# A change to a kernel

A Trainium2 kernel in Tile. Each change is traced through the code before it is run; then its result is given, and at the end why.

## The inputs

From the reference program:

~~~python
D_MODEL = 2048
BATCH = 1
SEQ = 512
DEPTH = 2
MEM_TOKENS = 256
EPS = 1e-6
ROPE_THETA = 10000.0
Q_BLOCK = 128
MLA_HEADS = D_MODEL // 256
QK_NOPE_DIM = 128
QK_ROPE_DIM = 64
QK_HEAD_DIM = QK_NOPE_DIM + QK_ROPE_DIM
V_HEAD_DIM = 128
Q_LORA_RANK = D_MODEL // 4
KV_LORA_RANK = D_MODEL // 8
MLA_WIDTH = MLA_HEADS * V_HEAD_DIM
CONV_WIDTH = D_MODEL // 4
CONV_K = 3
MEM_HEADS = 4
MEM_HEAD_DIM = D_MODEL // 16
MEM_WIDTH = MEM_HEADS * MEM_HEAD_DIM
MIX_WIDTH = MLA_WIDTH + CONV_WIDTH + MEM_WIDTH
IN_SPLITS = (Q_LORA_RANK, KV_LORA_RANK, QK_ROPE_DIM, CONV_WIDTH, CONV_WIDTH, CONV_WIDTH, MEM_WIDTH, MIX_WIDTH)
IN_COLS = Q_LORA_RANK + KV_LORA_RANK + QK_ROPE_DIM + 3 * CONV_WIDTH + MEM_WIDTH + MIX_WIDTH
kernel_name = "hybrid_mla_shortconv_memory_encoder"
_drawn_inputs = setup_inputs
def setup_inputs(seed: int = 0) -> dict:
    key = jax.random.key(seed)
    ks = jax.random.split(key, 16)
    f32 = jnp.float32
    def w(k, shape, fan_in):
        return jax.random.normal(k, shape, f32) * (fan_in ** -0.5)
    def gain(k, shape):
        return 1.0 + 0.02 * jax.random.normal(k, shape, f32)
    x = jax.random.normal(ks[0], (BATCH, SEQ, D_MODEL), f32)
    mem = jax.random.normal(ks[1], (BATCH, MEM_TOKENS, D_MODEL), f32)
    offset = jax.random.randint(ks[2], (BATCH, 1), 0, 4096, dtype=jnp.int32)
    positions = (offset + jnp.arange(SEQ, dtype=jnp.int32)[None, :]).astype(jnp.int32)
    return {
        "x": x,
        "mem": mem,
        "positions": positions,
        "pre_norm_g": gain(ks[3], (DEPTH, D_MODEL)),
        "w_in": w(ks[4], (DEPTH, D_MODEL, IN_COLS), D_MODEL),
        "q_norm_g": gain(ks[5], (DEPTH, Q_LORA_RANK)),
        "w_uq": w(ks[6], (DEPTH, Q_LORA_RANK, MLA_HEADS * QK_HEAD_DIM), Q_LORA_RANK),
        "kv_norm_g": gain(ks[7], (DEPTH, KV_LORA_RANK)),
        "w_ukv": w(ks[8], (DEPTH, KV_LORA_RANK, MLA_HEADS * (QK_NOPE_DIM + V_HEAD_DIM)), KV_LORA_RANK),
        "conv_w": w(ks[9], (DEPTH, CONV_K, CONV_WIDTH), CONV_K),
        "mem_norm_g": gain(ks[10], (DEPTH, D_MODEL)),
        "w_mk": w(ks[11], (DEPTH, D_MODEL, MEM_WIDTH), D_MODEL),
        "w_mv": w(ks[12], (DEPTH, D_MODEL, MEM_WIDTH), D_MODEL),
        "w_o": w(ks[13], (DEPTH, MIX_WIDTH, D_MODEL), MIX_WIDTH),
        "post_norm_g": gain(ks[14], (DEPTH, D_MODEL)),
    }
def setup_inputs(seed=0):
    import zlib
    import numpy as np
    out = dict(_drawn_inputs(seed))
    spreads = {}
    factors = {'q_norm_g': 8.0, 'kv_norm_g': 8.0, 'mem_norm_g': 8.0}
    for name, (base, spread) in spreads.items():
        noise = np.random.default_rng([zlib.crc32(name.encode()), seed]).standard_normal(out[name].shape)
        drawn = base * np.exp(spread * noise) if base else spread * noise
        out[name] = __import__('jax').numpy.asarray(drawn.astype(out[name].dtype))
    for name, factor in factors.items():
        out[name] = (out[name] * factor).astype(out[name].dtype)
    return out
~~~

## The kernel

This version passes the check below. Parts that the changes do not touch are left out, as marked.

~~~python
import concourse.bass as bass
import concourse.tile as tile
from concourse import mybir
from concourse.masks import make_identity
F32 = mybir.dt.float32
F32R = mybir.dt.float32r
I32 = mybir.dt.int32
AF = mybir.ActivationFunctionType
ALU = mybir.AluOpType
AX = mybir.AxisListType
P = 128
D = 2048
S = 512
KT = D // P
NT = S // P
MT = 256
HEADS = 8
NOPE = 128
ROPE = 64
HALF = ROPE // 2
QR_ = 512
KVR = 256
EPS = 1e-6
O_Q, O_KV, O_PE = 0, 512, 768
O_GB, O_GC, O_XI, O_QM, O_G = 832, 1344, 1856, 2368, 2880
SC_MLA = 192 ** -0.5
SC_MEM = 128 ** -0.5
# ... lines 28 to 37 left out
    rest = 1 / (2 * pi)
    parts = []
    for _ in range(n):
# ... lines 41 to 56 left out
    def add(self, fn, descs=()):
        self.steps.append((list(descs), fn))
    def run(self, wraw, whi, wlo):
        nc = self.nc
        seq = [d for descs, _ in self.steps for d in descs]
# ... lines 62 to 66 left out
                t = wraw.tile([P, 1024], F32, tag="wr", name=f"wr{c}")
# ... lines 68 to 85 left out
                    hi = whi.tile([P, 1024], F32R, tag="wh", name=f"wh{c}")
# ... lines 87 to 111 left out
def encoder(tc, x, mem, positions, pre_norm_g, w_in, q_norm_g, w_uq, kv_norm_g, w_ukv, conv_w,
# ... lines 113 to 115 left out
    depth = w_in.shape[0]
    pr = Program(nc, tc)
    es = ExitStack()
    def pool(name, bufs=1, **kw):
        return tc.tile_pool(name=name, bufs=bufs, reuse_waits="tile", **kw)
    const = es.enter_context(pool("const"))
    stat = es.enter_context(pool("stat", bufs=4))
    wraw = es.enter_context(pool("wraw", bufs=3))
    whi = es.enter_context(pool("whi", bufs=2))
    wlo = es.enter_context(pool("wlo", bufs=2))
    hpool = es.enter_context(pool("h"))
    big = es.enter_context(pool("big", bufs=4))
    mkv = es.enter_context(pool("mkv"))
    psA = es.enter_context(tc.tile_pool(name="psA", bufs=4, space=bass.MemoryType.PSUM))
    psS = es.enter_context(tc.tile_pool(name="psS", bufs=2, space=bass.MemoryType.PSUM))
    psM = es.enter_context(tc.tile_pool(name="psM", bufs=2, space=bass.MemoryType.PSUM))
    dram = es.enter_context(tc.tile_pool(name="dram", bufs=1, space=bass.MemoryType.DRAM))
    G = {}
    n_id = [0]
# ... lines 135 to 140 stand in the diff
        return psS.tile([P, w], dt, tag="sc", name=nm("sc"))
    def pms(w=512, dt=F32):
        return psM.tile([P, w], dt, tag="ms", name=nm("ms"))
    def small(w=1, tag="st"):
        return stat.tile([P, w], F32, tag=tag, name=nm("st"))
    def mm3(ps, a, b, first, last):
        (ah, al), (bh, bl) = a, b
        nc.tensor.matmul(ps, ah, bh, start=first, stop=False)
        nc.tensor.matmul(ps, ah, bl, start=False, stop=False)
        nc.tensor.matmul(ps, al, bh, start=False, stop=last)
    def split_to(hi, lo, src):
        nc.scalar.copy(hi, src)
        nc.vector.tensor_tensor(lo, src, hi.bitcast(F32), op=ALU.subtract)
    def rsqrt_mean(ssq, n, w=1):
        ms = small(w, "ms")
        nc.gpsimd.tensor_scalar(ms, ssq, 1.0 / n, EPS, op0=ALU.mult, op1=ALU.add)
        r = small(w, "r")
        nc.gpsimd.tensor_tensor(r, ms, G["mhalf"][:, :w], op=ALU.pow)
        return r
    def row(t, src):
        nc.scalar.dma_start(t, src.partition_broadcast(P))
    def setup():
        ident = const.tile([P, P], F32, name="ident")
# ... lines 164 to 168 left out
        ones = const.tile([P, P], F32, name="ones")
        nc.gpsimd.memset(ones, 1.0)
        G.update(ident=ident, identr=identr, mhalf=mhalf, ones=ones)
    def tables():
        pool_ = G["ap"]
        n = NT * HALF
        scr = pool_.tile([P, 6, n], F32, tag="KH", name="ropescr")
# ... lines 176 to 198 left out
        for shift, dst in ((0.0, None), (0.25, cos2)):
            src = tot
            if shift:
                nc.vector.tensor_scalar_add(q, tot, shift)
                src = q
# ... lines 204 to 216 left out
        G.update(cos2=cos2, sin2=sin2)
    def open_pool(key, name):
        def f():
            cm = pool(name)
            G[key + "_cm"] = cm
            G[key] = cm.__enter__()
        return f
    def close_pool(key):
        def f():
            G.pop(key + "_cm").__exit__(None, None, None)
            G.pop(key)
        return f
    def mem_begin():
        bp = G["bp"]
        G["mH"] = bp.tile([P, KT, MT], F32R, tag="mH", name=nm("mH"))
        G["mL"] = bp.tile([P, KT, MT], F32R, tag="mL", name=nm("mL"))
    def mem_chunk(l, c):
        def f():
            bp = G["bp"]
            cs = slice(c * 512, (c + 1) * 512)
            raw = bp.tile([P, 2, 512], F32, tag="hs", name=nm("mraw"), bufs=2)
            nc.scalar.dma_start(raw, mem[0].rearrange("(t p) c -> p t c", p=P)[:, :, cs])
            g = bp.tile([P, 512], F32, tag="mg", name=nm("mg"), bufs=2)
            row(g, mem_norm_g[l, cs])
            if l == 0:
                if c == 0:
                    G["mssq"] = const.tile([P, 2, 4], F32, name="mssq")
                for t in range(2):
# ... lines 245 to 250 stand in the diff
                    for t in range(2):
                        nc.tensor.transpose(ps[:, (2 * j + t) * P:(2 * j + t + 1) * P],
# ... lines 253 to 259 stand in the diff
        ms = const.tile([P, 2], F32, name="mms")
# ... lines 261 to 274 stand in the diff
        return Chunk(w[kp * 256:(kp + 1) * 256, col:col + n].rearrange("(a p) c -> p a c", p=P), **kw)
    def mem_proj(l):
        def kstep(pair, kg):
            def f(ch):
                hi, lo = (a.rearrange("p (j c) -> p j c", j=4) for a in ch)
                if kg == 0:
                    G[f"ma{pair}"] = [acc(), acc()]
                a = G[f"ma{pair}"]
                for i in range(2):
                    for j in range(4):
                        kt = 4 * kg + j
                        mm3(a[i][:, :MT],
                            (hi[:, j, i * P:(i + 1) * P], lo[:, j, i * P:(i + 1) * P]),
                            (G["mH"][:, kt, :], G["mL"][:, kt, :]), kt == 0, kt == KT - 1)
                if kg == 3:
                    if pair == 0:
                        G["mkf"] = mkv.tile([P, 4, MT], F32, tag="mkf", name=nm("mkf"))
                    for i in range(2):
                        nc.vector.tensor_tensor(G["mkf"][:, 2 * pair + i, :], a[i][:, :MT], G["rrow"], op=ALU.mult)
            return f
        def vstep(kp):
            def f(ch):
                hi, lo = (a.rearrange("p (j c) -> p j c", j=2) for a in ch)
                if kp == 0:
                    G["ma0"] = [acc(), acc()]
                a = G["ma0"]
                for t in range(2):
                    for j in range(2):
                        kt = 2 * kp + j
                        sl = slice(t * P, (t + 1) * P)
                        mm3(a[t], (G["mH"][:, kt, sl], G["mL"][:, kt, sl]),
                            (hi[:, j, :], lo[:, j, :]), kt == 0, kt == KT - 1)
                if kp == 7:
                    G["mvf"] = mkv.tile([P, 2, 512], F32, tag="mvf", name=nm("mvf"))
                    for t in range(2):
                        nc.scalar.activation(G["mvf"][:, t, :], a[t], AF.Copy, scale=G["rm"][:, t:t + 1])
            return f
        steps = []
        for kg in range(4):
            for pair in range(2):
                steps.append(([pair_desc(w_mk[l], pair * 256, kg)], kstep(pair, kg)))
        for kp in range(8):
            steps.append(([row_desc(w_mv[l], 0, kp)], vstep(kp)))
        return steps
    def alloc_h():
        G["h"] = [(hpool.tile([P, 4, S], F32R, tag=f"hH{g}", name=nm("hH")),
                   hpool.tile([P, 4, S], F32R, tag=f"hL{g}", name=nm("hL"))) for g in range(4)]
    def norm_tile(t, xt, l):
        bp = G["bp"]
        n = bp.tile([P, D], F32, tag="hs", name=nm("hs"), bufs=2)
        ssq = small()
        nc.scalar.activation(n, xt, AF.Square, accum_out=ssq)
# ... lines 327 to 329 left out
    def transpose_tile(t, n):
        for q in range(4):
            ps = pms()
            for j in range(4):
                kt = 4 * q + j
                nc.tensor.transpose(ps[:, j * P:(j + 1) * P], n[:, kt * P:(kt + 1) * P], G["ident"])
            p3 = ps.rearrange("p (j c) -> p j c", j=4)
            split_to(G["h"][q][0][:, :, t * P:(t + 1) * P], G["h"][q][1][:, :, t * P:(t + 1) * P], p3)
    def load_g1(l):
        def f():
            G["g1row"] = G["bp"].tile([P, D], F32, tag="g1", name=nm("g1row"))
            row(G["g1row"], pre_norm_g[l])
        return f
    def first_norm(t):
        def f():
            xt = G["bp"].tile([P, D], F32, tag="x", name=nm("x"), bufs=2)
            nc.scalar.dma_start(xt, x[0, t * P:(t + 1) * P, :])
            G[f"hs{t}"] = norm_tile(t, xt, 0)
        return f
    def first_trans(t):
        return lambda: transpose_tile(t, G.pop(f"hs{t}"))
    def hs_kt(kt, sl=slice(None)):
# ... lines 352 to 358 stand in the diff
                    G["la"] = [acc() for _ in range(NT)]
                for t in range(NT):
                    for j in range(2):
# ... lines 362 to 397 stand in the diff
            nc.vector.tensor_tensor(m1, kp, G["cos2"], op=ALU.mult)
# ... lines 399 to 463 stand in the diff
                    nc.vector.tensor_tensor(m1[:, :, s, :], q4[:, :, s, :],
                                            cos[:, s:s + 1, :].broadcast_to([P, 4, HALF]), op=ALU.mult)
# ... lines 466 to 481 stand in the diff
        kdesc = Chunk(w_ukv[l].rearrange("(a p) c -> p a c", p=P)[:, :, pair * 512:(pair + 1) * 512])
        def fq(i):
            def g(*ch):
                ap = G["ap"]
                if ch:
                    G["qw"] = ch[0]
                    G["Q"] = tuple(ap.tile([P, 2, S], F32R, tag=tg, name=nm(tg)) for tg in ("QH", "QL"))
                hi, lo = (a[:, i * 512:(i + 1) * 512].rearrange("p (j c) -> p j c", j=4) for a in G["qw"])
                cH, cL = G["cq"]
                ps = psc()
                for j in range(4):
                    mm3(ps, (hi[:, j, :], lo[:, j, :]), (cH[:, j, :], cL[:, j, :]), j == 0, j == 3)
                split_to(G["Q"][0][:, i, :], G["Q"][1][:, i, :], ps)
            return g
        def fk(i):
            def g(*ch):
                ap = G["ap"]
                if ch:
                    G["kw"] = tuple(a.rearrange("p (j c) -> p j c", j=2) for a in ch[0])
                    G["K"] = tuple(ap.tile([P, 2, S], F32R, tag=tg, name=nm(tg)) for tg in ("KH", "KL"))
                hi, lo = G["kw"]
                cH, cL = G["ckv"]
                ps = psc()
                for j in range(2):
                    mm3(ps, (hi[:, j, i * 256:i * 256 + P], lo[:, j, i * 256:i * 256 + P]),
                        (cH[:, j, :], cL[:, j, :]), j == 0, j == 1)
                split_to(G["K"][0][:, i, :], G["K"][1][:, i, :], ps)
            return g
        def fv(b):
            def g():
                ap = G["ap"]
                if b == 0:
                    G["V"] = tuple(ap.tile([P, NT, 256], F32R, tag=tg, name=nm(tg)) for tg in ("VH", "VL"))
                hi, lo = (a.rearrange("p j (h c) -> p j h c", h=2)[:, :, :, NOPE:] for a in G["kw"])
                cH, cL = G["ckv"]
                ps = pms()
                for i in range(2):
                    sl = slice((2 * b + i) * P, (2 * b + i + 1) * P)
                    for j in range(2):
                        mm3(ps[:, i * 256:(i + 1) * 256].rearrange("p (h c) -> p h c", h=2),
                            (cH[:, j, sl], cL[:, j, sl]), (hi[:, j], lo[:, j]), j == 0, j == 1)
                p3 = ps.rearrange("p (i c) -> p i c", i=2)
                split_to(G["V"][0][:, 2 * b:2 * b + 2, :], G["V"][1][:, 2 * b:2 * b + 2, :], p3)
            return g
        return [([qdesc], fq(0)), ([], fq(1)), ([kdesc], fk(0)), ([], fk(1)), ([], fv(0)), ([], fv(1))]
    def mem_kv_steps(l, pair):
        def f():
            ap = G["ap"]
            G["K"] = tuple(ap.tile([P, 2, MT], F32R, tag=tg, name=nm(tg)) for tg in ("KH", "KL"))
            G["V"] = tuple(ap.tile([P, 2, 256], F32R, tag=tg, name=nm(tg)) for tg in ("VH", "VL"))
# ... lines 532 to 538 stand in the diff
        def score(t):
            def g():
                ap = G["ap"]
                QH, QL = G["Q"]
                KH, KL = G["K"]
                sl = slice(t * P, (t + 1) * P)
                ps = psc()[:, :keys]
                mm3(ps, (QH[:, i, sl], QL[:, i, sl]), (KH[:, i, :], KL[:, i, :]), True, rope_i is None)
                if rope_i is not None:
                    q = G["QR"][:, rope_i, sl]
                    nc.tensor.matmul(ps, q, G["KA"], start=False, stop=False)
                    nc.tensor.matmul(ps, q, G["KB"], start=False, stop=True)
                nmax = small(1, "nm")
                nc.vector.tensor_reduce(nmax, ps, axis=AX.X, op=ALU.max, negate=True)
                nb = small(1, "nb")
                nc.vector.tensor_scalar_mul(nb, nmax, scale)
                pt = ap.tile([P, keys], F32, tag="P", name=nm("P"), bufs=2)
                tot = small(1, "tot")
                nc.scalar.activation(pt, ps, AF.Exp, bias=nb, scale=scale, accum_out=tot)
                rec = small(1, "rec")
                nc.vector.reciprocal(rec, tot)
                nc.vector.tensor_scalar_mul(pt, pt, rec)
                st[t] = pt
            return g
        def trans(t):
            def g():
                ap = G["ap"]
                if t % 2 == 0:
                    st["PT"] = tuple(ap.tile([P, kts, 256], F32R, tag=tg, name=nm(tg)) for tg in ("PTH", "PTL"))
                pt = st.pop(t)
                ps = pms()[:, :keys]
                for k in range(kts):
                    nc.tensor.transpose(ps[:, k * P:(k + 1) * P], pt[:, k * P:(k + 1) * P], G["ident"])
                sl = slice((t % 2) * P, (t % 2 + 1) * P)
                split_to(st["PT"][0][:, :, sl], st["PT"][1][:, :, sl], ps.rearrange("p (k c) -> p k c", k=kts))
            return g
# ... lines 575 to 581 stand in the diff
                for k in range(kts):
                    mm3(st["o"][:, b * 256:(b + 1) * 256], (VH[:, k, ds], VL[:, k, ds]),
                        (PH[:, k, :], PL[:, k, :]), k == 0, k == kts - 1)
                if b == 1:
# ... lines 586 to 593 stand in the diff
        def step(kg):
            def f(ch):
                hi, lo = (a.rearrange("p (j c) -> p j c", j=4) for a in ch)
                if kg == 0:
                    st["a"] = [acc(), acc()]
                for i in range(2):
                    for j in range(4):
                        kt = 4 * kg + j
                        mm3(st["a"][i], (hi[:, j, i * P:(i + 1) * P], lo[:, j, i * P:(i + 1) * P]),
                            hs_kt(kt), kt == 0, kt == KT - 1)
                if kg == 3:
                    for i in range(2):
                        evac(i, st["a"][i])
            return f
        for kg in range(4):
            out_.append(([pair_desc(w_in[l], col, kg)], step(kg)))
        return out_
    def gate_pair(l, p):
        def evac(i, ps):
            j = 2 * p + i
            if 8 <= j < 12:
                s = G["ap"].tile([P, S], F32, tag="P", name=nm("sg"), bufs=2)
                nc.scalar.activation(s, ps, AF.Silu)
                nc.vector.tensor_tensor(G["y"][j], G["y"][j], s, op=ALU.mult)
            else:
                nc.scalar.activation(G["y"][j], ps, AF.Silu)
        return feature_pair(l, O_G + p * 256, evac)
    def qmem_pair(l, p):
        def evac(i, ps):
            if i == 0:
                G.setdefault("Qm", {})[p] = tuple(
                    G["ap"].tile([P, 2, S], F32R, tag=tg, name=nm(tg)) for tg in ("QH", "QL"))
            split_to(G["Qm"][p][0][:, i, :], G["Qm"][p][1][:, i, :], ps)
        return feature_pair(l, O_QM + p * 256, evac)
    def conv_pairs(l, p):
        st = {}
        def ev_gc(i, ps):
            nc.scalar.copy(G["y"][8 + 2 * p + i], ps)
        def ev_xi(i, ps):
            if i == 0:
                st["u"] = G["ap"].tile([P, 2, S + 2], F32, tag="u", name=nm("u"))
# ... lines 635 to 637 left out
            y, u, w = G["y"][8 + c], st["u"], G["cw"]
            nc.vector.tensor_tensor(u[:, i, 1:S + 1], ps, y, op=ALU.mult)
            nc.vector.tensor_scalar_mul(y, u[:, i, 0:S], w[:, 0, c:c + 1])
            for k in (1, 2):
                nc.vector.scalar_tensor_tensor(y, u[:, i, k:k + S], w[:, k, c:c + 1], y, op0=ALU.mult, op1=ALU.add)
        def ev_gb(i, ps):
            y = G["y"][8 + 2 * p + i]
            nc.vector.tensor_tensor(y, ps, y, op=ALU.mult)
        return (feature_pair(l, O_GC + p * 256, ev_gc) + feature_pair(l, O_XI + p * 256, ev_xi)
                + feature_pair(l, O_GB + p * 256, ev_gb))
    def start_mix(l):
        def f():
            G["big"] = [big.tile([P, 4, S], F32, tag="big", name=nm("y")) for _ in range(4)]
            G["y"] = [G["big"][j // 4][:, j % 4, :] for j in range(16)]
            cw = const.tile([P, 3, 4], F32, tag=f"cw{l}", name=f"cw{l}")
            with nc.allow_non_contiguous_dma("conv taps"):
                for k in range(3):
# ... lines 655 to 713 stand in the diff
        tiles = [(hpool.tile([P, 4, S], F32R, tag=f"hH{g}", name=nm("yH")),
                  hpool.tile([P, 4, S], F32R, tag=f"hL{g}", name=nm("yL"))) for g in range(4)]
        for n, kp in enumerate(KORDER):
            for i in range(2):
                kt = 2 * kp + i
                H, L = tiles[n // 2]
                s = (n % 2) * 2 + i
                split_to(H[:, s, :], L[:, s, :], G["y"][kt])
                G["yT"][kt] = (H[:, s, :], L[:, s, :])
    def out_proj(l):
        st = {}
        last = l == depth - 1
        hold = 8 if last else 3
        def products(ch, kp, t, first, final):
            hi, lo = (a.rearrange("p (j c) -> p j c", j=2) for a in ch)
            sl = slice(t * P, (t + 1) * P)
            for j in range(2):
                yH, yL = G["yT"][2 * kp + j]
                mm3(st["a"][t], (yH[:, sl], yL[:, sl]), (hi[:, j, :], lo[:, j, :]),
                    first and j == 0, final and j == 1)
        def evac(cg, t):
            cs = slice(cg * 512, (cg + 1) * 512)
            nc.scalar.activation(psc(), st["a"][t], AF.Square, accum_out=st["ssq"][t][:, cg:cg + 1])
            nc.vector.tensor_tensor(st["og"][t][:, cs], st["a"][t], st[f"g{cg}"], op=ALU.mult)
        def gain(cg):
            st[f"g{cg}"] = G["bp"].tile([P, 512], F32, tag="g2", name=nm("g2"), bufs=2)
            row(st[f"g{cg}"], post_norm_g[l, cg * 512:(cg + 1) * 512])
        def step(cg, n):
            def f(ch):
# ... lines 743 to 746 left out
                if n == 0:
                    st["a"] = [acc() for _ in range(NT)]
                    if cg == 0:
                        st["og"] = [big.tile([P, D], F32, tag="big", name=nm("og")) for _ in range(NT)]
# ... lines 751 to 765 left out
        def held(n):
            if last:
                if n < 6:
                    return lambda c: tuple(
                        G["bp"].tile([P, 1024], F32R, tag=f"fin{k}{n}", name=f"fin{k}{n}") for k in "hl")
                return None
            if n == 7:
                return lambda c: tuple(mkv.tile([P, 1024], F32R, tag=tg, name=nm("wx")) for tg in ("mkf", "mvf"))
# ... lines 774 to 781 left out
    def residual_begin(l):
        def f():
            if l == depth - 1:
                G["src"], G["dst"] = G["dst"], out[0]
            else:
                load_g1(l + 1)()
                G["src"], G["dst"] = x[0], dram.tile([S, D], F32, name=nm("xs"))
        return f
    def residual(l, st, t):
        last = l == depth - 1
        rows = slice(t * P, (t + 1) * P)
        xt = G["bp"].tile([P, D], F32, tag="x", name=nm("xr"), bufs=2)
        nc.scalar.dma_start(xt, G["src"][rows, :])
        tot = small(1, "tot2")
        nc.vector.tensor_reduce(tot, st["ssq"][t], axis=AX.X, op=ALU.add)
        r = rsqrt_mean(tot, D)
        w = 512 if last else D
        for c in range(0, D, w):
            cs = slice(c, c + w)
            nc.vector.scalar_tensor_tensor(xt[:, cs], st["og"][t][:, cs], r, xt[:, cs], op0=ALU.mult, op1=ALU.add)
# ... lines 802 to 846 stand in the diff
def kernel(**inputs):
    import numpy as np
    import concourse.bacc as bacc
    from concourse.bass_utils import run_bass_kernel_spmd
    nc = bacc.Bacc("TRN2", target_bir_lowering=False, num_devices=1, dynamic_dma_scratch_size=1024)
    arrays, args = {}, []
    named = [(n, np.ascontiguousarray(inputs[n])) for n in _INS]
    named.append(("inv_freq", np.array(INV_FREQ, np.float32)))
    for name, a in named:
        arrays[f"in_{name}_dram"] = a
        args.append(nc.dram_tensor(f"in_{name}_dram", a.shape, mybir.dt.from_np(a.dtype), kind="ExternalInput").ap())
    args.append(nc.dram_tensor("out_0_dram", (1, S, D), F32, kind="ExternalOutput").ap())
# ... lines 859 to 862 left out
~~~

## The check

Each version is built for the chip and then run in the instruction-level simulator with its race detector on. The run must end, and the outputs must be finite and agree with the reference within bounds. A version can fail by a data race, a semaphore race, a deadlock, NaN or inf, wrong values, a read of memory that it has not written, or a refusal by the build. The simulator fills memory that was never written with NaN and refuses most reads of bytes that still belong to an earlier tile. Tile gives a tile its slot at its first write; tiles of one tag take their slots in the order in which the code first writes them, while other ready work may be reordered; a deadlock over slots is found when the kernel is built.

## Change 1, to the kernel above

~~~diff
--- before.py
+++ after.py
@@ -135,6 +135,12 @@
     def nm(s):
         n_id[0] += 1
         return f"{s}_{n_id[0]}"
+    def add(*items):
+        for o in items:
+            if isinstance(o, tuple):
+                pr.add(o[1], o[0])
+            else:
+                pr.add(o)
     def acc(w=512, dt=F32):
         return psA.tile([P, w], dt, tag="acc", name=nm("acc"))
     def psc(w=512, dt=F32):
@@ -245,6 +251,9 @@
                     nc.scalar.activation(psc(), raw[:, t, :], AF.Square, accum_out=G["mssq"][:, t, c:c + 1])
             for t in range(2):
                 nc.vector.tensor_tensor(raw[:, t, :], raw[:, t, :], g, op=ALU.mult)
+            G[f"mraw{c}"] = raw
+        def b():
+            raw = G.pop(f"mraw{c}")
             for q in range(2):
                 ps = pms()
                 for j in range(2):
@@ -253,7 +262,7 @@
                                             raw[:, t, (2 * q + j) * P:(2 * q + j + 1) * P], G["ident"])
                 kt = 4 * c + 2 * q
                 split_to(G["mH"][:, kt:kt + 2, :], G["mL"][:, kt:kt + 2, :], ps.rearrange("p (j c) -> p j c", j=2))
-        return f
+        return f, b
     def mem_scale():
         ssq = const.tile([P, 2], F32, name="mssq2")
         nc.vector.tensor_reduce(ssq, G["mssq"], axis=AX.X, op=ALU.add)
@@ -261,14 +270,17 @@
         nc.gpsimd.tensor_scalar(ms, ssq, 1.0 / D, EPS, op0=ALU.mult, op1=ALU.add)
         rm = const.tile([P, 2], F32, name="rm")
         nc.gpsimd.tensor_tensor(rm, ms, G["mhalf"][:, :2], op=ALU.pow)
+        rb = G["bp"].tile([P, 2, P], F32, tag="hs", name="rb", bufs=2)
+        for t in range(2):
+            nc.vector.tensor_scalar_mul(rb[:, t, :], G["ones"], rm[:, t:t + 1])
+        G["rm"], G["rb"] = rm, rb
+    def mem_scale_row():
         rrow = const.tile([P, MT], F32, name="rrow")
         ps = psc()
         for t in range(2):
-            rb = G["bp"].tile([P, P], F32, tag="hs", name=f"rb{t}", bufs=2)
-            nc.vector.tensor_scalar_mul(rb, G["ones"], rm[:, t:t + 1])
-            nc.tensor.matmul(ps[:, t * P:(t + 1) * P], rb, G["ident"], start=True, stop=True)
+            nc.tensor.matmul(ps[:, t * P:(t + 1) * P], G["rb"][:, t, :], G["ident"], start=True, stop=True)
         nc.scalar.copy(rrow, ps[:, :MT])
-        G["rm"], G["rrow"] = rm, rrow
+        G["rrow"] = rrow
     def pair_desc(w, col, kg, n=256):
         return Chunk(w[kg * 512:(kg + 1) * 512, col:col + n].rearrange("(a p) c -> p a c", p=P))
     def row_desc(w, col, kp, n=512, **kw):
@@ -352,7 +364,7 @@
         hH, hL = G["h"][kt // 4]
         return hH[:, kt % 4, sl], hL[:, kt % 4, sl]
     def latents(l):
-        def lat_step(kp, w, post):
+        def lat_step(kp, w):
             def f(ch):
                 hi, lo = (a[:, :2 * w].rearrange("p (j c) -> p j c", j=2) for a in ch)
                 if kp == 0:
@@ -362,36 +374,35 @@
                         kt = 2 * kp + j
                         mm3(G["la"][t][:, :w], hs_kt(kt, slice(t * P, (t + 1) * P)),
                             (hi[:, j, :], lo[:, j, :]), kt == 0, kt == KT - 1)
-                if kp == 7:
-                    post()
             return f
-        def latent_norm(raw, n, src_row, tagH, grow):
+        def normalise(views, n, grow):
+            ssq = small(NT, "ssq4")
+            jt = G["ap"].tile([P, n], F32, tag="P", name=nm("junk"), bufs=2)
+            for t, v in enumerate(views):
+                nc.scalar.activation(jt, v, AF.Square, accum_out=ssq[:, t:t + 1])
+            r = rsqrt_mean(ssq, n, NT)
+            for t, v in enumerate(views):
+                nc.vector.scalar_tensor_tensor(v, v, r[:, t:t + 1], grow, op0=ALU.mult, op1=ALU.mult)
+        def transpose_latent(views, n, tag):
             ap = G["ap"]
-            ssq, cs = small(NT, "ssq4"), []
-            jt = ap.tile([P, n], F32, tag="P", name=nm("junk"), bufs=2)
-            for t in range(NT):
-                nc.scalar.activation(jt, raw[:, t, :n], AF.Square, accum_out=ssq[:, t:t + 1])
-            r = rsqrt_mean(ssq, n, NT)
-            for t in range(NT):
-                nc.vector.scalar_tensor_tensor(raw[:, t, :n], raw[:, t, :n], r[:, t:t + 1], grow,
-                                               op0=ALU.mult, op1=ALU.mult)
             k = n // P
-            cH = ap.tile([P, k, S], F32R, tag=tagH + "H", name=nm("cH"))
-            cL = ap.tile([P, k, S], F32R, tag=tagH + "L", name=nm("cL"))
+            cH = ap.tile([P, k, S], F32R, tag=tag + "H", name=nm("cH"))
+            cL = ap.tile([P, k, S], F32R, tag=tag + "L", name=nm("cL"))
             for j in range(k):
                 ps = pms()
                 for t in range(NT):
-                    nc.tensor.transpose(ps[:, t * P:(t + 1) * P], raw[:, t, j * P:(j + 1) * P], G["ident"])
+                    nc.tensor.transpose(ps[:, t * P:(t + 1) * P], views[t][:, j * P:(j + 1) * P], G["ident"])
                 split_to(cH[:, j, :], cL[:, j, :], ps)
-            G[tagH] = (cH, cL)
-        def kv_post():
+            G[tag] = (cH, cL)
+        def kv_a():
             ap = G["ap"]
             grow = ap.tile([P, KVR], F32, tag="PTL", name=nm("kvg"))
             row(grow, kv_norm_g[l])
             raw = ap.tile([P, NT, KVR + ROPE], F32, tag="QR", name=nm("kvraw"))
             for t in range(NT):
                 nc.scalar.copy(raw[:, t, :], G["la"][t][:, :KVR + ROPE])
-            latent_norm(raw, KVR, kv_norm_g[l], "ckv", grow)
+            st["kv"] = [raw[:, t, :KVR] for t in range(NT)]
+            normalise(st["kv"], KVR, grow)
             kp = raw[:, :, KVR:].rearrange("p t (s i) -> p t s i", s=2)
             scr = ap.tile([P, 2, NT, 2, HALF], F32, tag="PTH", name=nm("kps"))
             m1, m2 = scr[:, 0], scr[:, 1]
@@ -399,65 +410,55 @@
             nc.vector.tensor_tensor(m2[:, :, 0, :], kp[:, :, 1, :], G["sin2"][:, :, 0, :], op=ALU.mult)
             nc.vector.tensor_tensor(m2[:, :, 1, :], kp[:, :, 0, :], G["sin2"][:, :, 1, :], op=ALU.mult)
             nc.vector.tensor_tensor(m1, m1, m2, op=ALU.add)
-            krA = ap.tile([P, NT, 2, ROPE], F32R, tag="qs", name=nm("krA"))
-            krB = ap.tile([P, NT, 2, ROPE], F32R, tag="krB", name=nm("krB"))
+            krA = ap.tile([P, NT, 2, ROPE], F32R, tag="qs", name=nm("krA"), bufs=2)
+            krB = ap.tile([P, NT, 2, ROPE], F32R, tag="qs", name=nm("krB"), bufs=2)
             kr = m1.rearrange("p t s i -> p t (s i)")
             for d in range(2):
                 nc.scalar.copy(krA[:, :, d, :], kr)
                 nc.vector.tensor_tensor(krB[:, :, d, :], kr, krA[:, :, d, :].bitcast(F32), op=ALU.subtract)
-            for key, src in (("KA", krA), ("KB", krB)):
+            st["kr"] = (krA, krB)
+        def kv_b():
+            transpose_latent(st["kv"], KVR, "ckv")
+            for key, src in zip(("KA", "KB"), st["kr"]):
                 ps = pms(dt=F32R)
                 for t in range(NT):
                     nc.tensor.transpose(ps[:, t * P:(t + 1) * P],
                                         src[:, t].rearrange("p d i -> p (d i)"), G["identr"])
-                G[key] = ap.tile([P, S], F32R, tag=key, name=nm(key))
+                G[key] = G["ap"].tile([P, S], F32R, tag=key, name=nm(key))
                 nc.scalar.copy(G[key], ps.bitcast(F32))
-        def q_post():
+        def q_a():
             ap = G["ap"]
             grow = ap.tile([P, QR_], F32, tag="VL", name=nm("qg"))
             row(grow, q_norm_g[l])
             raw = [ap.tile([P, NT // 2, QR_], F32, tag=tg, name=nm("qraw")) for tg in ("QH", "QL")]
+            st["q"] = [raw[t // 2][:, t % 2, :] for t in range(NT)]
             for t in range(NT):
-                nc.scalar.copy(raw[t // 2][:, t % 2, :], G["la"][t])
-            ssq = small(NT, "ssq4")
-            jt = ap.tile([P, QR_], F32, tag="P", name=nm("junk"), bufs=2)
-            for t in range(NT):
-                nc.scalar.activation(jt, raw[t // 2][:, t % 2, :], AF.Square, accum_out=ssq[:, t:t + 1])
-            r = rsqrt_mean(ssq, QR_, NT)
-            for t in range(NT):
-                v = raw[t // 2][:, t % 2, :]
-                nc.vector.scalar_tensor_tensor(v, v, r[:, t:t + 1], grow, op0=ALU.mult, op1=ALU.mult)
-            k = QR_ // P
-            cH = ap.tile([P, k, S], F32R, tag="cqH", name=nm("cqH"))
-            cL = ap.tile([P, k, S], F32R, tag="cqL", name=nm("cqL"))
-            for j in range(k):
-                ps = pms()
-                for t in range(NT):
-                    nc.tensor.transpose(ps[:, t * P:(t + 1) * P],
-                                        raw[t // 2][:, t % 2, j * P:(j + 1) * P], G["ident"])
-                split_to(cH[:, j, :], cL[:, j, :], ps)
-            G["cq"] = (cH, cL)
-        for kp in range(8):
-            pr.add(lat_step(kp, KVR + ROPE, kv_post), [row_desc(w_in[l], O_KV, kp, KVR + ROPE)])
-        for kp in range(8):
-            pr.add(lat_step(kp, QR_, q_post), [row_desc(w_in[l], O_Q, kp)])
+                nc.scalar.copy(st["q"][t], G["la"][t])
+            normalise(st["q"], QR_, grow)
+        def q_b():
+            transpose_latent(st["q"], QR_, "cq")
+        st = {}
+        kv = [([row_desc(w_in[l], O_KV, kp, KVR + ROPE)], lat_step(kp, KVR + ROPE)) for kp in range(8)]
+        q = [([row_desc(w_in[l], O_Q, kp)], lat_step(kp, QR_)) for kp in range(8)]
+        add(*kv, kv_a, *q[:2], kv_b, *q[2:], q_a)
+        return q_b
     def q_rope_steps(l, grp):
         wl = w_uq[l].rearrange("(a p) (h c) -> p a h c", p=P, c=NOPE + ROPE)
         desc = Chunk(*[wl[:, a, grp * 4:grp * 4 + 4, NOPE:] for a in range(4)])
-        def f(t):
-            def g(*ch):
-                ap = G["ap"]
-                if ch:
-                    G["rw"] = tuple(a.rearrange("p (j c) -> p j c", j=4) for a in ch[0])
-                    G["QR"] = ap.tile([P, 4, S], F32R, tag="QR", name=nm("QR"))
-                hi, lo = G["rw"]
-                cH, cL = G["cq"]
-                ps = pms()
+        st = {}
+        def products(ch):
+            hi, lo = (a.rearrange("p (j c) -> p j c", j=4) for a in ch)
+            cH, cL = G["cq"]
+            G["QR"] = G["ap"].tile([P, 4, S], F32R, tag="QR", name=nm("QR"))
+            for t in range(NT):
+                if t % 2 == 0:
+                    bank = psc()
+                ps = bank[:, (t % 2) * 256:(t % 2 + 1) * 256]
                 sl = slice(t * P, (t + 1) * P)
                 for j in range(4):
-                    mm3(ps[:, :256], (cH[:, j, sl], cL[:, j, sl]), (hi[:, j, :], lo[:, j, :]), j == 0, j == 3)
-                q4 = ps[:, :256].rearrange("p (h s i) -> p h s i", h=4, s=2)
-                scr = ap.tile([P, 2, 4, 2, HALF], F32, tag="P", name=nm("rscr"), bufs=2)
+                    mm3(ps, (cH[:, j, sl], cL[:, j, sl]), (hi[:, j, :], lo[:, j, :]), j == 0, j == 3)
+                q4 = ps.rearrange("p (h s i) -> p h s i", h=4, s=2)
+                scr = G["ap"].tile([P, 2, 4, 2, HALF], F32, tag="P", name=nm("rscr"), bufs=2)
                 m1, m2 = scr[:, 0], scr[:, 1]
                 cos, sin = G["cos2"][:, t], G["sin2"][:, t]
                 for s in range(2):
@@ -466,16 +467,20 @@
                     nc.vector.tensor_tensor(m2[:, :, s, :], q4[:, :, 1 - s, :],
                                             sin[:, s:s + 1, :].broadcast_to([P, 4, HALF]), op=ALU.mult)
                 nc.vector.tensor_tensor(m1, m1, m2, op=ALU.add)
-                qs = ap.tile([P, 4, 2, ROPE], F32R, tag="qs", name=nm("qs"))
-                mr = m1.rearrange("p h s i -> p h (s i)")
+                st[t] = scr
+        def turn(t):
+            def g():
+                ap = G["ap"]
+                qs = ap.tile([P, 4, 2, ROPE], F32R, tag="qs", name=nm("qs"), bufs=2)
+                mr = st.pop(t)[:, 0].rearrange("p h s i -> p h (s i)")
                 split_to(qs[:, :, 0, :], qs[:, :, 1, :], mr)
                 pt = pms(dt=F32R)
                 for h in range(4):
                     nc.tensor.transpose(pt[:, h * P:(h + 1) * P],
                                         qs[:, h].rearrange("p s i -> p (s i)"), G["identr"])
-                nc.scalar.copy(G["QR"][:, :, sl], pt.bitcast(F32).rearrange("p (h c) -> p h c", h=4))
+                nc.scalar.copy(G["QR"][:, :, t * P:(t + 1) * P], pt.bitcast(F32).rearrange("p (h c) -> p h c", h=4))
             return g
-        return [([desc], f(0))] + [([], f(t)) for t in range(1, NT)]
+        return [([desc], products)] + [turn(t) for t in range(NT)]
     def qkv_steps(l, pair):
         wl = w_uq[l].rearrange("(a p) (h c) -> p a h c", p=P, c=NOPE + ROPE)
         qdesc = Chunk(*[wl[:, :, 2 * pair + i, :NOPE] for i in range(2)])
@@ -532,7 +537,7 @@
             split_to(G["K"][0], G["K"][1], G["mkf"][:, 2 * pair:2 * pair + 2, :])
             split_to(G["V"][0], G["V"][1], G["mvf"][:, :, pair * 256:(pair + 1) * 256])
             G["Q"] = G["Qm"][pair]
-        return [([], f)]
+        return [f]
     def head_steps(j, i, rope_i, keys, scale):
         kts = keys // P
         st = {}
@@ -575,7 +580,7 @@
         def av(b):
             def g():
                 if b == 0:
-                    st["o"] = psc()
+                    st["o"] = acc()
                 VH, VL = G["V"]
                 PH, PL = st["PT"]
                 ds = slice(i * P, (i + 1) * P)
@@ -586,8 +591,7 @@
                     y = G["y"][j]
                     nc.vector.tensor_tensor(y, st["o"], y, op=ALU.mult)
             return g
-        return [([], s) for s in (score(0), score(1), trans(0), trans(1), av(0),
-                                  score(2), score(3), trans(2), trans(3), av(1))]
+        return {"S": [score(t) for t in range(NT)], "T": [trans(t) for t in range(NT)], "A": [av(b) for b in range(2)]}
     def feature_pair(l, col, evac):
         out_ = []
         st = {}
@@ -655,59 +659,51 @@
                     nc.scalar.dma_start(cw[:, k, :], conv_w[l, k].rearrange("(c p) -> p c", p=P))
             G["cw"] = cw
         return f
-    def mixer(l):
+    def mixer(l, q_b):
         feats = []
         for p in range(4):
             feats += gate_pair(l, p)
         feats += conv_pairs(l, 0) + conv_pairs(l, 1)
-        nq = len(feats)
-        feats += gate_pair(l, 6) + gate_pair(l, 7)
-        feats += gate_pair(l, 4) + gate_pair(l, 5)
-        att = []
+        feats += gate_pair(l, 4)[:4]
+        feats += qmem_pair(l, 0) + gate_pair(l, 6) + qmem_pair(l, 1) + gate_pair(l, 7) + gate_pair(l, 5)
+        slots = [[] for _ in range(len(feats))]
+        slots[1] += [q_b]
+        def project(pair, s0):
+            qkv = qkv_steps(l, pair)
+            slots[s0] += qkv[:2]
+            slots[s0 + 1] += qkv[2:]
+            if pair % 2 == 0:
+                r = q_rope_steps(l, pair // 2)
+                slots[s0 + 2] += r[:1]
+                slots[s0 + 3] += r[1:3]
+                slots[s0 + 4] += r[3:]
+        def heads(a, b, s0):
+            for h, k in ((a, s0), (b, s0 + 4)):
+                slots[k] += h["S"][0:2]
+                slots[k + 1] += h["T"][0:2]
+                slots[k + 2] += h["A"][0:1] + h["S"][2:4]
+                slots[k + 3] += h["T"][2:4]
+                slots[k + 4] += h["A"][1:2]
+        base = 2
+        project(0, base)
+        base += 4
         for pair in range(4):
-            if pair % 2 == 0:
-                att += q_rope_steps(l, pair // 2)
-            att += qkv_steps(l, pair)
-            for i in range(2):
-                h = 2 * pair + i
-                att += head_steps(h, i, h % 4, S, SC_MLA)
-        qm = [qmem_pair(l, p) for p in range(2)]
-        matt = []
-        for pair in range(2):
-            m = []
-            m += mem_kv_steps(l, pair)
-            for i in range(2):
-                m += head_steps(12 + 2 * pair + i, i, None, MT, SC_MEM)
-            matt.append(m)
-        nA, nF = len(att), len(feats) - 16
-        done = 0
-        for k, f in enumerate(feats[:nF]):
-            pr.add(f[1], f[0])
-            want = nA * (k + 1) // nF
-            while done < want:
-                pr.add(att[done][1], att[done][0])
-                done += 1
-        rest = feats[nF:]
-        m = None
-        seq = qm[0] + rest[:4] + [None] + rest[4:8] + qm[1] + rest[8:]
-        queue = []
-        for k, f in enumerate(seq):
-            if f is None:
-                queue += matt[0]
-                continue
-            pr.add(f[1], f[0])
-            if k == 16:
-                while queue:
-                    d, g = queue.pop(0)
-                    pr.add(g, d)
-                queue += matt[1]
-            for _ in range(3):
-                if queue:
-                    d, g = queue.pop(0)
-                    pr.add(g, d)
-        while queue:
-            d, g = queue.pop(0)
-            pr.add(g, d)
+            hd = [head_steps(2 * pair + i, i, (2 * pair + i) % 4, S, SC_MLA) for i in range(2)]
+            heads(*hd, base)
+            if pair < 3:
+                project(pair + 1, base + 7)
+            base += 11
+        for pair, base in ((0, 48), (1, 56)):
+            slots[base - 1] += mem_kv_steps(l, pair)
+            for i, k in ((0, base), (1, base + 3)):
+                h = head_steps(12 + 2 * pair + i, i, None, MT, SC_MEM)
+                slots[k] += h["S"][0:2]
+                slots[k + 1] += h["T"][0:2] + h["S"][2:4]
+                slots[k + 2] += h["A"][0:1]
+                slots[k + 3] += h["T"][2:4]
+                slots[k + 4] += h["A"][1:2]
+        for f, sl in zip(feats, slots):
+            add(f, *sl)
     KORDER = [4, 5, 0, 1, 2, 3, 6, 7]
     def split_y():
         G["yT"] = {}
@@ -802,45 +798,40 @@
             nc.sync.dma_start(G["dst"][rows, cs], xt[:, cs])
         if not last:
             G[f"hs{t}"] = norm_tile(t, xt, l + 1)
-    def add(*items):
-        for o in items:
-            if isinstance(o, tuple):
-                pr.add(o[1], o[0])
-            else:
-                pr.add(o)
     add(setup, open_pool("bp", "bp0"), mem_begin)
     ms = mem_proj(0)
+    mc = [mem_chunk(0, c) for c in range(4)]
     nt, tr = [first_norm(t) for t in range(NT)], [first_trans(t) for t in range(NT)]
-    for kg in range(4):
-        add(mem_chunk(0, kg), *([mem_scale] if kg == 3 else []), *ms[2 * kg:2 * kg + 2])
-        if kg == 1:
-            add(load_g1(0), alloc_h)
-        if kg >= 2:
-            add(nt[kg - 2])
-    add(*ms[8:10], tr[0], nt[2], *ms[10:12], tr[1], nt[3], *ms[12:14], tr[2], *ms[14:], tr[3], close_pool("bp"))
+    add(mc[0][0], mc[1][0], mc[0][1], ms[0], mc[1][1], mc[2][0], ms[1], ms[2], mc[2][1], mc[3][0], ms[3], ms[4],
+        mc[3][1], mem_scale, load_g1(0), alloc_h, nt[0], ms[5], mem_scale_row, ms[6], nt[1], *ms[7:10], tr[0], nt[2],
+        *ms[10:12], tr[1], nt[3], *ms[12:14], tr[2], *ms[14:15], tr[3], ms[15], close_pool("bp"))
     for l in range(depth):
         add(open_pool("ap", f"ap{l}"))
         if l == 0:
             add(tables)
         add(start_mix(l))
-        latents(l)
-        mixer(l)
+        q_b = latents(l)
+        mixer(l, q_b)
         add(close_pool("ap"), open_pool("bp", f"bp{l + 1}"), split_y)
         os_ = out_proj(l)
         if l + 1 < depth:
             add(mem_begin)
+            mc = [mem_chunk(l + 1, c) for c in range(4)]
             for k, o in enumerate(os_[:-1]):
                 if k % 5 == 2 and k // 5 < 4:
-                    add(mem_chunk(l + 1, k // 5))
+                    add(mc[k // 5][0])
+                if k % 5 == 4 and k // 5 < 4:
+                    add(mc[k // 5][1])
                 if k == 22:
                     add(residual_begin(l))
                 add(o)
             ms = mem_proj(l + 1)
-            add(os_[-1], alloc_h, *ms[:4], tr[0], *ms[4:8], tr[1], *ms[8:12], tr[2], *ms[12:], tr[3])
+            add(os_[-1], alloc_h, *ms[:3], tr[0], *ms[3:6], tr[1], *ms[6:10], tr[2], *ms[10:14], tr[3], *ms[14:])
         else:
             add(*os_[:-8], residual_begin(l), *os_[-8:])
         add(close_pool("bp"))
-    pr.run(wraw, whi, wlo)
+    with tc.manual_schedule(engines={mybir.EngineType.PE}):
+        pr.run(wraw, whi, wlo)
     es.close()
 _INS = ["x", "mem", "positions", "pre_norm_g", "w_in", "q_norm_g", "w_uq", "kv_norm_g", "w_ukv", "conv_w",
         "mem_norm_g", "w_mk", "w_mv", "w_o", "post_norm_g"]
~~~

### Trace

1. The diff, in order.
 - `add` moves to the top of `encoder`.
 - `mem_chunk` returns (f, b); `raw` (bp tag `hs`, 2 bufs) is carried in `G["mraw{c}"]`.
 - `mem_scale` writes one `rb` [P,2,P] in tag `hs`; `mem_scale_row` does the matmuls and writes `rrow`.
 - `latents`: each latent splits into evacuate/normalise and transpose parts; `krB` moves to tag `qs`, which gets 2 bufs.
 - `q_rope_steps`: one `products` step packs two t per `sc` bank and keeps four `P` tiles; `turn(t)` follows.
 - `av` accumulates in `acc`; `head_steps` returns a dict.
 - `mixer` gets an explicit slot table.
 - Memory and transpose steps are reordered, and PE is put under `manual_schedule`.

2. Types and names. `pair_desc` steps stay tuples, which `add` unpacks as `pr.add(o[1], o[0])`; `q_b`, `turn` and head functions are plain callables. `st` in `latents` is bound before any step runs. The tags become `ckvH`, `ckvL`, `cqH`, `cqL`; `G["ckv"]` and `G["cq"]` are the keys later read. These agree.

3. Memory start, l=0. Order: c0a, c1a, c0b, ms0, c1b, c2a, ms1, ms2, c2b, c3a, ms3, ms4, c3b. ms0 and ms1 need kt 0..3 (chunk 0), ms2 and ms3 need chunk 1, ms4 needs chunk 2, ms5 needs chunk 3: each b comes first. c2a takes the `hs` slot of raw0, last read by c0b, already issued. Closed.

4. Is `rrow` ready, and can `rb` jam `hs`? `kstep(0,3)` is ms6 and reads `G["rrow"]`; `mem_scale_row` sits between ms5 and ms6. The `hs` sequence is raw2, raw3, rb, hs0, hs1: hs0 takes raw3's slot (freed by c3b), hs1 takes rb's (freed before ms6). hs2 follows tr[0] and hs3 follows tr[1]. `rb` is F32 against the F32 `ident`, as before. `rm` precedes the v steps. Closed.

5. Latents. `kv_a` copies all four `la` banks before q[0] allocates four new `acc` tiles. The two `qs` slots hold krA and krB, both [P,4,2,64] = 2048 bytes; `kv_b` transposes them after q[1], before any `turn`. `kvraw` (tag `QR`) is last read in `kv_b`, well before `products`. `q_b` runs in slot 1 and reads QH/QL; fq(0) rewrites those tags in slot 2. One extra `qs` slot replaces the `krB` slot, so space is unchanged.

6. Four live `P` tiles with two slots: can `products` deadlock under a fixed PE order? t=0,1 use bank A, t=2,3 bank B. Tile serialises a same-bank pair of two engines within a tile, so the t=3 matmuls wait for VectorE's reads of t=2, which write scr2, which waits for scr0's release. scr0's only readers beyond its own computation are in turn(0)'s `split_to(qs...)`: a ScalarE copy and a VectorE subtract. Neither needs PE; the `qs` slots were freed by earlier transposes (krA/krB, or turns 2 and 3 of the first group). Those two operations come later in code, but only PE has a fixed order; ready work on the others may move ahead. So scr0 frees, scr2 is written, and t=3 proceeds. scr3 likewise needs only turn(1)'s split into the second `qs` slot. turn(2)'s qs takes slot 0 after turn(0)'s transposes, which follow t=3 on PE. No cycle closes.

7. Do packed halves damage `has_written`? The Trainium skill's PSUM page says a first matmul clears bits for the whole bank. Group t=0 has done j=3 before t=1 starts, and PE writes in issue order, so no open sum is lost. Data in the other half stays. The same holds for A0 and A1 in `o`.

8. Mixer table by hand. Features: gates 0..15, conv 16..39, gate4 40..43, qmem0 44..47, gate6 48..51, qmem1 52..55, gate7 56..59, gate5 60..63. Length 64. Bases are 6, 17, 28, 39; project at 2, 13, 24, 35. The last MLA A1 is at 47; memory heads end at 63. No index exceeds 63.

9. Tags Q, K, V, QR between pairs. For base 17, head b has k=21: S2,S3 in 23, T2,T3 in 24, A1 in 25. project(2,24) rewrites Q in 24 after S3, K and V in 25 after A1, QR in 26. Turns fill 27 and 28, and slot 28 lists turns 2,3 before scores of head 4. Scores read full QR columns for their t only after these. Head b of base 6 gives the same pattern at 13 and 14.

10. Memory tail. qmem0 evacuates at 47 into QH/QL; the last old score is in 45. `mem_kv_steps(0)` is in slot 47 after A1. The i=1 head has k=51, with its S2,S3 in 52; qmem1 evacuates at 55. Slot 55 has A1 of head 13, then `mem_kv_steps(1)`. Gate 6 finishes in 51 and head 12 multiplies y in 52; gate 7 in 59, head 14 in 60. Conv ends at 39, gate4 multiplies in 43.

11. PE order against `P`, `PT` and banks. Each S pair is followed by its T pair before the next S; in memory slot k+1 it is T0,T1,S2,S3. `sg` in 43 follows T2,T3 in 42; in 63 it follows T in 62. PT for T2 follows A0, and the next head's T0 follows A1 (slot base+4 lists A1 first). `acc`: at slot 20, o from 19 plus two feature tiles make three; the pair of 16..19 is evacuated without PE. Four buffers suffice.

12. Layer 1. Chunks: a at k=2,7,12,17, b at k=4,9,14,19, residual_begin at 22, so both `hs` slots are free by then. The residual norms want four `hs` tiles with two slots; hs2 waits for tr[0], which on PE follows ms0..2, and these read mH and weights, not hs2. Exact residual placement is in lines left out, as is the prefetch in `Program.run`; the printed lines hold qw and kw within one slot each, a shorter span than before.

13. Weighing. No printed place shows a missing writer, an early overwrite or a PE-order cycle. The riskiest new access is the write of scr2 while bank B holds back the t=3 matmuls; `split_to(qs[:, :, 0, :], qs[:, :, 1, :], mr)` closes it, since it frees scr0 without PE. The remaining doubt is a cycle under fixed PE order in the unseen weight pipeline. The forecast is that the version passes.

Verdict before the run: it passes the check (chance of passing: 82 in 100).

### Result

The version passed the check.

## Why change 1 passed

A near version deadlocked:

~~~text
DeadlockException: Deadlock detected!
Tile u_406_3828 (needed by I-3829, InstMemset from kernel.py::635) is waiting for a slot of tag 'u' of pool 'ap0' (bufs=1); all of that tag's slots are held by u_291_2939.
Tile wh37_1587 (needed by I-1589, InstTensorCopy from kernel.py::90) is waiting for a slot of tag 'wh' of pool 'whi' (bufs=2); all of that tag's slots are held by wh35_1534, wh36_1564.
Tile wr40_1695 (needed by I-1696, InstDMACopy from kernel.py::76) is waiting for a slot of tag 'wr' of pool 'wraw' (bufs=3); all of that tag's slots are held by wr37_1562, wr38_1585, wr39_1620.
[cut]
~~~

From that version to this one:

~~~diff
--- before.py
+++ after.py
@@ -446,18 +446,18 @@
         wl = w_uq[l].rearrange("(a p) (h c) -> p a h c", p=P, c=NOPE + ROPE)
         desc = Chunk(*[wl[:, a, grp * 4:grp * 4 + 4, NOPE:] for a in range(4)])
-        def f(t):
-            def g(*ch):
-                ap = G["ap"]
-                if ch:
-                    G["rw"] = tuple(a.rearrange("p (j c) -> p j c", j=4) for a in ch[0])
-                    G["QR"] = ap.tile([P, 4, S], F32R, tag="QR", name=nm("QR"))
-                hi, lo = G["rw"]
-                cH, cL = G["cq"]
-                ps = pms()
+        st = {}
+        def products(ch):
+            hi, lo = (a.rearrange("p (j c) -> p j c", j=4) for a in ch)
+            cH, cL = G["cq"]
+            G["QR"] = G["ap"].tile([P, 4, S], F32R, tag="QR", name=nm("QR"))
+            for t in range(NT):
+                if t % 2 == 0:
+                    bank = psc()
+                ps = bank[:, (t % 2) * 256:(t % 2 + 1) * 256]
                 sl = slice(t * P, (t + 1) * P)
                 for j in range(4):
-                    mm3(ps[:, :256], (cH[:, j, sl], cL[:, j, sl]), (hi[:, j, :], lo[:, j, :]), j == 0, j == 3)
-                q4 = ps[:, :256].rearrange("p (h s i) -> p h s i", h=4, s=2)
-                scr = ap.tile([P, 2, 4, 2, HALF], F32, tag="P", name=nm("rscr"), bufs=2)
+                    mm3(ps, (cH[:, j, sl], cL[:, j, sl]), (hi[:, j, :], lo[:, j, :]), j == 0, j == 3)
+                q4 = ps.rearrange("p (h s i) -> p h s i", h=4, s=2)
+                scr = G["ap"].tile([P, 2, 4, 2, HALF], F32, tag="P", name=nm("rscr"), bufs=2)
                 m1, m2 = scr[:, 0], scr[:, 1]
                 cos, sin = G["cos2"][:, t], G["sin2"][:, t]
@@ -468,6 +468,10 @@
                                             sin[:, s:s + 1, :].broadcast_to([P, 4, HALF]), op=ALU.mult)
                 nc.vector.tensor_tensor(m1, m1, m2, op=ALU.add)
+                st[t] = scr
+        def turn(t):
+            def g():
+                ap = G["ap"]
                 qs = ap.tile([P, 4, 2, ROPE], F32R, tag="qs", name=nm("qs"), bufs=2)
-                mr = m1.rearrange("p h s i -> p h (s i)")
+                mr = st.pop(t)[:, 0].rearrange("p h s i -> p h (s i)")
                 split_to(qs[:, :, 0, :], qs[:, :, 1, :], mr)
                 pt = pms(dt=F32R)
@@ -475,7 +479,7 @@
                     nc.tensor.transpose(pt[:, h * P:(h + 1) * P],
                                         qs[:, h].rearrange("p s i -> p (s i)"), G["identr"])
-                nc.scalar.copy(G["QR"][:, :, sl], pt.bitcast(F32).rearrange("p (h c) -> p h c", h=4))
+                nc.scalar.copy(G["QR"][:, :, t * P:(t + 1) * P], pt.bitcast(F32).rearrange("p (h c) -> p h c", h=4))
             return g
-        return [([desc], f(0))] + [([], f(t)) for t in range(1, NT)]
+        return [([desc], products)] + [turn(t) for t in range(NT)]
     def qkv_steps(l, pair):
         wl = w_uq[l].rearrange("(a p) (h c) -> p a h c", p=P, c=NOPE + ROPE)
@@ -667,7 +671,11 @@
         def project(pair, s0):
             qkv = qkv_steps(l, pair)
-            r = q_rope_steps(l, pair // 2) if pair % 2 == 0 else [None] * 4
-            for k, items in enumerate(((qkv[0], r[0]), (qkv[1], r[1]), (qkv[2], qkv[3], r[2]), (qkv[4], qkv[5], r[3]))):
-                slots[s0 + k] += [i for i in items if i is not None]
+            slots[s0] += qkv[:2]
+            slots[s0 + 1] += qkv[2:]
+            if pair % 2 == 0:
+                r = q_rope_steps(l, pair // 2)
+                slots[s0 + 2] += r[:1]
+                slots[s0 + 3] += r[1:3]
+                slots[s0 + 4] += r[3:]
         def heads(a, b, s0):
             for h, k in ((a, s0), (b, s0 + 4)):
~~~

The easiest place to break is the weight pool: `whi` has `bufs=2`, and the version's PE order is fixed by `manual_schedule`. The near version kept `G["rw"]` for four `f(t)` steps and put `(qkv[0], r[0])` in one slot and `(qkv[1], r[1])` in the next.

Counting chunks, 16 memory and 16 latent ones give 0 to 31, features 32 to 34 follow, then q weights 35, rope weights 36 and the next feature 37. The message says the same: `wh37_1587` waits while `wh35_1534, wh36_1564` hold both slots. The step that frees 35 is `fq(1)`, and the rope steps freeing 36 come later still. On PE all of these follow feature 37's matmuls. The `wr` and `u` waits are likely downstream.

Here `slots[s0] += qkv[:2]` ends the q weights before the next feature, `qkv[2:]` does so for the k/v weights, and `products(ch)` uses the rope weights in one step; `turn(t)` reads `scr`, `qs` and `identr`, and no weights. No projection chunk stays open across a feature chunk.

The original kernel also spread `f(t)` over feature chunks, but finished them before `qkv_steps`, so one held chunk left one slot, and it had no manual PE order.

The deciding rule, slots of a tag against fixed order, comes from the code and the message.

The trace in hindsight. The forecast was right. The closest step is 12, "hold qw and kw within one slot each", but it did not count `whi` slots or name the rope chunk; step 13 left "the unseen weight pipeline" as its doubt. Step 6 looked for the cycle in `P` tiles, where its argument holds.

Step 3 is false in "ms5 needs chunk 3": steps come in pairs per `kg`, so ms5 is `kg` 2, pair 1, and needs chunk 2; ms6 is the first to need chunk 3. Its conclusion stands.

The slot numbers of steps 8 to 11 recount correctly. Step 12 rested on left-out residual and `Program.run` lines. The pass settles the build-time slot doubts there; chip behaviour was not run.

To carry over. When multi-step consumers are placed between other weight chunks under a fixed PE order, number the chunks and count those of one tag open at each new one against that tag's `bufs`: a chunk whose last reader comes after the next chunk's matmuls keeps its slot.
